# A change to a kernel

A Trainium2 kernel in Tile. Each change is traced through the code before it is run; then its result is given, and at the end why.

## The inputs

From the reference program:

~~~python
D_MODEL = 1024
BATCH = 1
SEQ = 512
DEPTH = 1
CHUNK = 64
N_MEM = 256
HEAD_DIM = 64
FOX_HEADS = 8
CHUNK_HEADS = 8
FOX_WIDTH = FOX_HEADS * HEAD_DIM
CHUNK_WIDTH = CHUNK_HEADS * HEAD_DIM
IN_COLS = 3 * FOX_WIDTH + FOX_HEADS + 3 * CHUNK_WIDTH
Q_BLOCK = 128
LEFT_CHUNKS = 8
REL_CLIP = 128
NUM_REL = CHUNK + REL_CLIP
MEM_HEADS = 4
MEM_HEAD_DIM = D_MODEL // MEM_HEADS
D_FF = -(-8 * D_MODEL // 768) * 256
EPS = 1e-6
NEG_INF = -1e30
kernel_name = "hybrid_fox_chunkrel_memxattn_block"
_drawn_inputs = setup_inputs
def setup_inputs(seed: int = 0) -> dict:
    key = jax.random.key(seed)
    ks = jax.random.split(key, 24)
    def nrm(k, shape, scale):
        return scale * jax.random.normal(k, shape, jnp.float32)
    def gain(k, n):
        return 1.0 + nrm(k, (DEPTH, n), 0.05)
    s_d = D_MODEL ** -0.5
    w_in = jnp.concatenate([
        nrm(ks[0], (DEPTH, D_MODEL, 3 * FOX_WIDTH), s_d),
        nrm(ks[1], (DEPTH, D_MODEL, FOX_HEADS), 0.1 * s_d),
        nrm(ks[2], (DEPTH, D_MODEL, 3 * CHUNK_WIDTH), s_d),
    ], axis=-1)
    b_fgate = jnp.linspace(3.0, 7.0, FOX_HEADS)[None, :] + nrm(ks[3], (DEPTH, FOX_HEADS), 0.3)
    return {
        "x": jax.random.normal(ks[4], (BATCH, SEQ, D_MODEL), jnp.float32),
        "mem": jax.random.normal(ks[5], (BATCH, N_MEM, D_MODEL), jnp.float32),
        "g_mix_pre": gain(ks[6], D_MODEL),
        "w_in": w_in,
        "b_fgate": b_fgate,
        "rel_bias": nrm(ks[7], (DEPTH, CHUNK_HEADS, NUM_REL), 0.5),
        "g_fox_out": gain(ks[8], FOX_WIDTH),
        "g_chunk_out": gain(ks[9], CHUNK_WIDTH),
        "w_out": nrm(ks[10], (DEPTH, D_MODEL, D_MODEL), s_d),
        "g_mix_post": gain(ks[11], D_MODEL),
        "g_mem_pre": gain(ks[12], D_MODEL),
        "g_mem_kv": gain(ks[13], D_MODEL),
        "w_mem_q": nrm(ks[14], (DEPTH, D_MODEL, D_MODEL), s_d),
        "w_mem_kv": nrm(ks[15], (DEPTH, D_MODEL, 2 * D_MODEL), s_d),
        "w_mem_o": nrm(ks[16], (DEPTH, D_MODEL, D_MODEL), s_d),
        "g_mem_post": gain(ks[17], D_MODEL),
        "g_ffn_pre": gain(ks[18], D_MODEL),
        "w_gate_up": nrm(ks[19], (DEPTH, D_MODEL, 2 * D_FF), s_d),
        "w_down": nrm(ks[20], (DEPTH, D_FF, D_MODEL), D_FF ** -0.5),
        "g_ffn_post": gain(ks[21], D_MODEL),
    }
def setup_inputs(seed=0):
    import zlib
    import numpy as np
    out = dict(_drawn_inputs(seed))
    spreads = {}
    factors = {}
    for name, (base, spread) in spreads.items():
        noise = np.random.default_rng([zlib.crc32(name.encode()), seed]).standard_normal(out[name].shape)
        drawn = base * np.exp(spread * noise) if base else spread * noise
        out[name] = __import__('jax').numpy.asarray(drawn.astype(out[name].dtype))
    for name, factor in factors.items():
        out[name] = (out[name] * factor).astype(out[name].dtype)
    return out
~~~

## The kernel

This version passes the check below. Parts that the changes do not touch are left out, as marked.

~~~python
# ... lines 1 to 4 stand in the diff
from concourse._compat import with_exitstack
from concourse.masks import make_identity
F32 = mybir.dt.float32
F32R = mybir.dt.float32r
AF = mybir.ActivationFunctionType
ALU = mybir.AluOpType
AX = mybir.AxisListType
P = 128
SEQ = 512
D = 1024
NT = SEQ // P
KB = D // P
FF = 2816
FB = FF // P
NMEM = 256
EPS = 1e-6
NEG = -1e30
# ... lines 22 to 29 stand in the diff
    tc: tile.TileContext,
    x: bass.AP,
    mem: bass.AP,
# ... lines 33 to 38 stand in the diff
    w_out: bass.AP,
    w_mem_q: bass.AP,
    w_mem_kv: bass.AP,
    w_mem_o: bass.AP,
    w_gate_up: bass.AP,
    w_down: bass.AP,
    out: bass.AP,
):
    nc = tc.nc
    act, dve, pool, pe = nc.scalar, nc.vector, nc.gpsimd, nc.tensor
    cst = ctx.enter_context(tc.tile_pool(name="cst", bufs=1))
    wp = ctx.enter_context(tc.tile_pool(name="wp", bufs=2))
    big = ctx.enter_context(tc.tile_pool(name="big", bufs=1))
    ps = ctx.enter_context(tc.tile_pool(name="ps", bufs=1, space=bass.MemoryType.PSUM))
    BANKS = {"a": 3, "s": 2, "t": 2, "o": 1}
    serial = [0]
    def bank(tag):
        serial[0] += 1
        return ps.tile([P, 512], F32, tag=tag, name=f"ps_{tag}{serial[0]}", bufs=BANKS[tag])
    def f32(ap):
        return ap.bitcast(F32)
    ident = cst.tile([P, P], F32, tag="ident", name="ident")
    make_identity(nc, ident)
    ones = cst.tile([P, 1], F32, tag="ones", name="ones")
    dve.memset(ones, 1.0)
# ... lines 64 to 84 stand in the diff
            r0 = (k0 + j) * P
            nc.sync.dma_start(
# ... lines 87 to 97 stand in the diff
        pe.matmul(dst, sl, mh, start=False, stop=last)
    def rstd_of(ms, n, name):
        r = small(n, name)
# ... lines 101 to 113 stand in the diff
            for kk in range(2):
                for j in range(n):
                    pe.transpose(
                        tp[:, kk * w + j * P : kk * w + (j + 1) * P],
                        scaled[j][:, (k + kk) * P : (k + kk + 1) * P],
                        ident,
                    )
            for kk in range(2):
                c = gc + k + kk
                h = dst_hi[:, k + kk, t0 : t0 + w]
                v = tp[:, kk * w : (kk + 1) * w]
                act.activation(h, v, AF.Copy, scale=gcol(c))
                dve.scalar_tensor_tensor(
                    out=dst_lo[:, k + kk, t0 : t0 + w],
                    in0=v,
                    scalar=gcol(c),
                    in1=f32(h),
# ... lines 131 to 158 stand in the diff
            pl = bp.tile([P, PTW], F32R, tag=f"ptl{b}", name=f"ptl{b}")
            z = slice(3 * PTS + 256, 3 * PTS + 384)
            pool.memset(f32(ph[:, z]), 0.0)
            pool.memset(f32(pl[:, z]), 0.0)
            pts.append((ph, pl))
        def span(t, i):
            if i == 0:
# ... lines 166 to 192 stand in the diff
                    act.activation(t[own, h, :], acc[own, :], AF.Copy, scale=0.125)
                    dve.scalar_tensor_tensor(
                        out=t[other, h, :],
                        in0=acc[own, :],
                        scalar=0.125,
                        in1=f32(t[own, h, :]),
                        op0=ALU.mult,
                        op1=ALU.subtract,
                    )
                q.append(t)
            def fin_k(b, acc):
                t = bp.tile([P, 2, SEQ], F32R, tag="T", name=f"T{name}{b}", bufs=3)
                l = bp.tile([P, SEQ], F32R, tag="L", name=f"L{name}{b}", bufs=3)
                for h, own, other in ((0, H0, H1), (1, H1, H0)):
                    act.copy(t[own, h, :], acc[own, :])
                    dve.tensor_tensor(
                        out=l[own, :], in0=acc[own, :], in1=f32(t[own, h, :]), op=ALU.subtract
                    )
# ... lines 211 to 273 stand in the diff
            dve.tensor_tensor(out=c40[32:40, :], in0=c, in1=f32(c40[0:8, :]), op=ALU.subtract)
            sel = cst.tile([40, 8], F32R, tag="sel", name="sel")
            pool.memset(f32(sel), 0.0)
            for r in (0, 32):
                dve.tensor_scalar(
                    out=sel[r : r + 8, :],
                    in0=ident[r : r + 8, r : r + 8],
# ... lines 281 to 285 left out
            tp = bank("t")
# ... lines 287 to 290 left out
        def fox_bias(h, c40, sel, ct):
            acc = bank("s")
            pe.matmul(acc, sel[:, h : h + 1].to_broadcast([40, P]), c40, start=True, stop=True)
            tiles = []
            for i in range(NT):
                n = (i + 1) * P
                t = bp.tile([P, SEQ], F32, tag="bi", name=f"fb{h}_{i}", bufs=4)
                act.activation(t[:, :n], acc[:, :n], AF.Identity, bias=ct[:, i, h : h + 1])
                pool.affine_select(
                    out=t[:, i * P : n],
                    in_=t[:, i * P : n],
                    pattern=[[-1, P]],
                    compare_op=ALU.is_ge,
                    fill=NEG,
                    base=0,
                    channel_multiplier=1,
                )
                tiles.append(t[:, :n])
            return tiles
        def chunk_bias(h):
            t = bp.tile([P, SEQ], F32, tag="bi", name=f"cb{h}", bufs=4)
            nc.sync.dma_start(t, rel[h])
            pool.memset(t[0:64, SEQ - 64 : SEQ], NEG)
            return [t[:, SEQ - (i + 1) * P :] for i in range(NT)]
        nhead = [0]
        def head(q, kt, kl, v, vh, h, bias, o):
            ph, pl = pts[nhead[0] % 2]
            nhead[0] += 1
            own, other = ((H0, H1), (H1, H0))[h]
            for i in range(NT):
                n = (i + 1) * P
                w = max(n, 256)
                ts = slice(i * P, n)
                s = bank("s")
                pe.matmul(s[:, :w], q[:, h, ts], kt[:, h, :w], start=True, stop=False)
                pe.matmul(s[:, :w], q[own, h, ts], kl[own, :w], start=False, stop=True)
                p = bp.tile([P, SEQ], F32, tag="P", name=f"p{nhead[0]}_{i}", bufs=3)
                nm, sm, rs = small(1, "nm"), small(1, "sm"), small(1, "rc")
                dve.tensor_tensor_reduce(
                    out=p[:, :n],
                    in0=s[:, :n],
                    in1=bias[i],
                    scale=-1.0,
                    scalar=BIG,
                    op0=ALU.add,
                    op1=ALU.min,
                    accum_out=nm,
                )
                act.activation(p[:, :n], p[:, :n], AF.Exp, bias=nm, scale=-1.0, accum_out=sm)
                dve.reciprocal(rs, sm)
                dve.tensor_scalar(out=p[:, :n], in0=p[:, :n], scalar1=rs, scalar2=None, op0=ALU.mult)
                tp = bank("t")
                for k in range(i + 1):
                    pe.transpose(tp[:, k * P : (k + 1) * P], p[:, k * P : (k + 1) * P], ident)
                t3 = tp[:, :n].rearrange("p (k c) -> p k c", c=P)
                act.copy(span(ph, i), t3)
                dve.tensor_tensor(out=span(pl, i), in0=t3, in1=f32(span(ph, i)), op=ALU.subtract)
            acc = bank("o")
            for k in range(NT):
                a = min(k * P, SEQ - 256)
                for m in (ph, pl):
                    pe.matmul(
                        acc[:, a:],
                        v[:, k, vh, :],
                        m[:, k * PTS + a : k * PTS + SEQ],
                        start=k == 0 and m is ph,
                        stop=k == NT - 1 and m is pl,
                    )
# ... lines 359 to 365 stand in the diff
            )
            if first:
# ... lines 368 to 374 stand in the diff
                pe.matmul(ss[:, t : t + 1], sq[:, t * P : (t + 1) * P], ones, start=True, stop=True)
            ms = small(NT, "gms")
            dve.tensor_scalar(
                out=ms, in0=ss[:, :NT], scalar1=1.0 / 512.0, scalar2=None, op0=ALU.mult
# ... lines 379 to 478 stand in the diff
                    cs = slice(b * P, (b + 1) * P)
                    mm3(
                        acc[:, b * 256 : (b + 1) * 256], hi[:, k, cs], lo[:, k, cs],
                        mT[:, 0, k, :], mT[:, 1, k, :], k == 0, k == KB - 1,
                    )
            a3 = acc.rearrange("p (b n) -> p b n", b=2)
            act.copy(kT[:, 0, 2 * c : 2 * c + 2, :], a3)
            dve.tensor_tensor(
# ... lines 487 to 494 stand in the diff
                for k in range(KB):
                    mm3(
                        acc[:, t * 256 : (t + 1) * 256], mT[:, 0, k, ts], mT[:, 1, k, ts],
                        hi[:, k, :], lo[:, k, :], k == 0, k == KB - 1,
                    )
            a3 = acc.rearrange("p (t n) -> p t n", t=2)
# ... lines 501 to 511 stand in the diff
                for k in range(KB):
                    mm3(acc, hi[:, k, cs], lo[:, k, cs], hh_[:, k, :], hl_[:, k, :], k == 0, k == KB - 1)
                act.activation(q[:, 0, b, :], acc, AF.Copy, scale=1.0 / 16.0)
                dve.scalar_tensor_tensor(
                    out=q[:, 1, b, :], in0=acc, scalar=1.0 / 16.0, in1=f32(q[:, 0, b, :]),
                    op0=ALU.mult, op1=ALU.subtract,
                )
            p = cp.tile([P, NT, NMEM], F32, tag="xp", name=f"xp{h}", bufs=2)
            for i in range(0, NT, 2):
                s = bank("s")
                for j in range(2):
                    ts = slice((i + j) * P, (i + j + 1) * P)
# ... lines 524 to 528 left out
                nm, sm, rs = small(2, "xnm"), small(2, "xsm"), small(2, "xrs")
# ... lines 530 to 532 left out
                for j in range(2):
                    act.activation(
                        p[:, i + j, :], s[:, j * 256 : (j + 1) * 256], AF.Exp,
                        bias=nm[:, j : j + 1], accum_out=sm[:, j : j + 1],
                    )
                dve.reciprocal(rs, sm)
                tp = bank("t")
# ... lines 540 to 550 left out
                cs = slice(i * P, (i + 2) * P)
                act.copy(pt[:, 0, :, cs], t3)
                dve.tensor_tensor(out=pt[:, 1, :, cs], in0=t3, in1=f32(pt[:, 0, :, cs]), op=ALU.subtract)
            for b in range(2):
                acc = bank("o")
                cs = slice((2 * h + b) * P, (2 * h + b + 1) * P)
                for k in range(2):
                    mm3(
                        acc, vm[:, 0, k, cs], vm[:, 1, k, cs], pt[:, 0, k, :], pt[:, 1, k, :],
                        k == 0, k == 1,
                    )
                act.copy(oTh[:, 2 * h + b, :], acc)
# ... lines 563 to 577 stand in the diff
                        hi, lo = w[k // 4]
                        mm3(
                            acc, oTh[:, k, ts], oTl[:, k, ts], hi[:, k % 4, :], lo[:, k % 4, :],
# ... lines 581 to 602 stand in the diff
                    cs = slice(b * P, (b + 1) * P)
                    for acc, wh_, wl_ in ((accs[b][0], ghi, glo), (accs[b][1], uhi, ulo)):
                        for k in range(KB):
                            mm3(
                                acc[:, piece[0] : piece[1]], wh_[:, k, cs], wl_[:, k, cs],
                                fh[:, k, piece[0] : piece[1]], fl[:, k, piece[0] : piece[1]],
                                k == 0, k == KB - 1,
                            )
            for b in range(2):
                j = 2 * u + b
                ga, ua = accs[b]
                s = fp.tile([P, SEQ], F32, tag="e0", name=f"silu{j}", bufs=1)
                act.activation(s, ga, AF.Silu)
# ... lines 616 to 626 stand in the diff
            def down(t, k0, n, hi, lo):
                ts = slice(t * P, (t + 1) * P)
                for k in range(n):
                    mm3(
                        accs[t], gh[:, k0 + k, ts], gl[:, k0 + k, ts], hi[:, k, :], lo[:, k, :],
# ... lines 632 to 641 stand in the diff
                yt = yd[:, t, cs]
                if half == 0:
                    act.activation(yt, accs[t], AF.Square, scale=1.0 / 32.0, accum_out=ss0[:, t : t + 1])
                    dve.tensor_tensor(out=yt, in0=accs[t], in1=gb3[:, cs], op=ALU.mult)
                    if t == NT - 1:
                        dve.tensor_scalar(out=ss0, in0=ss0, scalar1=EPS, scalar2=None, op0=ALU.add)
# ... lines 648 to 662 left out
def kernel(**inputs):
# ... lines 664 to 666 left out
    from concourse import mybir as _mybir
    from concourse.bass_utils import run_bass_kernel_spmd as _run
    def col(name):
        v = _np.asarray(inputs[name])[0]
        return _np.ascontiguousarray(v.reshape(-1, P).T)
    rb = _np.asarray(inputs["rel_bias"])[0]
    row = _np.concatenate(
# ... lines 674 to 685 stand in the diff
    )
    arrs = [
        _np.asarray(inputs["x"])[0],
        _np.asarray(inputs["mem"])[0],
# ... lines 690 to 695 stand in the diff
    ] + [_np.asarray(inputs[n])[0] for n in _WEIGHTS]
    nc = _bacc.Bacc("TRN2", target_bir_lowering=False, num_devices=1)
    feeds, args = {}, []
    for i, a in enumerate(arrs):
        a = _np.ascontiguousarray(a)
        feeds[f"in_{i}_dram"] = a
        args.append(
            nc.dram_tensor(f"in_{i}_dram", a.shape, _mybir.dt.from_np(a.dtype), kind="ExternalInput").ap()
        )
    args.append(nc.dram_tensor("out_0_dram", (SEQ, D), _mybir.dt.float32, kind="ExternalOutput").ap())
# ... lines 706 to 709 left out
~~~

## The check

Each version is built for the chip and then run in the instruction-level simulator with its race detector on. The run must end, and the outputs must be finite and agree with the reference within bounds. A version can fail by a data race, a semaphore race, a deadlock, NaN or inf, wrong values, a read of memory that it has not written, or a refusal by the build. The simulator fills memory that was never written with NaN and refuses most reads of bytes that still belong to an earlier tile. Tile gives a tile its slot at its first write; tiles of one tag take their slots in the order in which the code first writes them, while other ready work may be reordered; a deadlock over slots is found when the kernel is built.

## Change 1, to the kernel above

~~~diff
--- before.py
+++ after.py
@@ -1,4 +1,4 @@
-from contextlib import ExitStack
+from contextlib import ExitStack, contextmanager
 import concourse.bass as bass
 import concourse.tile as tile
 from concourse import mybir
@@ -22,8 +22,8 @@
 BIG = 3.0e38
 PTS = 384
 PTW = 3 * PTS + 512
-G_MIX, G_MEMQ, G_MEMKV, G_FFN, G_FOX, G_CHK, B_F = 0, 8, 16, 24, 32, 36, 40
-NG = 41
+G_MEMQ, G_MEMKV, G_FFN, G_FOX, G_CHK, B_F = 0, 8, 16, 24, 28, 32
+NG = 40
 @with_exitstack
 def hybrid_block_kernel(
     ctx: ExitStack,
@@ -33,6 +33,7 @@
     w_in: bass.AP,
     rel: bass.AP,
     gains: bass.AP,
+    g_mix_pre: bass.AP,
     g_mix_post: bass.AP,
     g_mem_post: bass.AP,
     g_ffn_post: bass.AP,
@@ -64,21 +65,28 @@
     mhalf = cst.tile([P, NT], F32, tag="mhalf", name="mhalf")
     dve.memset(mhalf, -0.5)
     gn = cst.tile([P, NG], F32, tag="gn", name="gn")
-    nc.scalar.dma_start(gn, gains)
     def gcol(c):
         return gn[:, c : c + 1]
     def small(n, name):
         serial[0] += 1
-        return cst.tile([P, n], F32, tag="small", name=f"{name}{serial[0]}", bufs=24)
-    def load_unit(w, k0, nkb, c0, ncol, dst=None):
-        serial[0] += 1
-        u = serial[0]
+        return cst.tile([P, n], F32, tag="small" if n <= NT else "wide", name=f"{name}{serial[0]}", bufs=24 if n <= NT else 4)
+    @contextmanager
+    def later(n):
+        tc.cur_priority += n
+        try:
+            yield
+        finally:
+            tc.cur_priority -= n
+    units = []
+    loaded = []
+    def load_unit(w, k0, nkb, c0, ncol, dst=None, between=None):
+        u = len(loaded)
         if dst is None:
             hi = wp.tile([P, nkb, ncol], F32R, tag="hi", name=f"hi{u}", bufs=2)
             lo = wp.tile([P, nkb, ncol], F32R, tag="lo", name=f"lo{u}", bufs=2)
         else:
-            hi, lo = dst
-        step = max(1, 1024 // ncol)
+            hi, lo = dst()
+        step = nkb if nkb * ncol <= 1024 else 4 if ncol < 512 else 2
         for j in range(0, nkb, step):
             n = min(step, nkb - j)
             raw = wp.tile([P, n, ncol], F32, tag="raw", name=f"raw{u}_{j}", bufs=3)
@@ -87,11 +95,20 @@
                 raw,
                 w[r0 : r0 + n * P, c0 : c0 + ncol].rearrange("(k p) n -> p k n", p=P),
             )
+            if between is not None and j == 0:
+                between()
             act.copy(hi[:, j : j + n, :], raw)
             dve.tensor_tensor(
                 out=lo[:, j : j + n, :], in0=raw, in1=f32(hi[:, j : j + n, :]), op=ALU.subtract
             )
-        return hi, lo
+        loaded.append((hi, lo))
+    used = [0]
+    def unit(ahead=1):
+        n = used[0]
+        used[0] += 1
+        while len(loaded) < min(n + 1 + ahead, len(units)):
+            load_unit(*units[len(loaded)])
+        return loaded[n]
     def mm3(dst, sh, sl, mh, ml, first, last):
         pe.matmul(dst, sh, mh, start=first, stop=False)
         pe.matmul(dst, sh, ml, start=False, stop=False)
@@ -101,13 +118,13 @@
         dve.tensor_scalar(out=r, in0=ms, scalar1=EPS, scalar2=None, op0=ALU.add)
         pool.tensor_tensor(out=r, in0=r, in1=mhalf[:, :n], op=ALU.pow)
         return r
-    def pre_norm(srcs, scaled, gc, dst_hi, dst_lo, t0):
-        n = len(srcs)
-        for s, xs in zip(srcs, scaled):
-            ms = small(1, "ms")
-            act.activation(xs, s, AF.Square, scale=1.0 / 32.0, accum_out=ms)
-            r = rstd_of(ms, 1, "rs")
-            dve.tensor_scalar(out=xs, in0=s, scalar1=r, scalar2=None, op0=ALU.mult)
+    def pre_stats(s, xs, junk=None):
+        ms = small(1, "ms")
+        act.activation(xs if junk is None else junk, s, AF.Square, scale=1.0 / 32.0, accum_out=ms)
+        r = rstd_of(ms, 1, "rs")
+        dve.tensor_scalar(out=xs, in0=s, scalar1=r, scalar2=None, op0=ALU.mult)
+    def pre_turn(scaled, gc, dst_hi, dst_lo, t0):
+        n = len(scaled)
         w = n * P
         for k in range(0, KB, 2):
             tp = bank("t")
@@ -131,28 +148,75 @@
                     op0=ALU.mult,
                     op1=ALU.subtract,
                 )
+    def bcast(g):
+        return bass.AP(g.tensor, g.offset, [[0, P], [1, D]])
+    def post_norm(y, gb, junk, xin, xout):
+        ms = small(1, "pms")
+        act.activation(junk, y, AF.Square, scale=1.0 / 32.0, accum_out=ms)
+        r = rstd_of(ms, 1, "prs")
+        dve.tensor_tensor(out=y, in0=y, in1=gb, op=ALU.mult)
+        dve.scalar_tensor_tensor(
+            out=xout, in0=y, scalar=r, in1=xin, op0=ALU.mult, op1=ALU.add
+        )
+    fox_order = (1, 0)
+    for side in range(2):
+        for g in fox_order if side == 0 else (0, 1):
+            c = (0, 1544)[side] + 256 * g
+            n = 264 if (side, g) == (0, 1) else 256
+            units += [(w_in, 0, KB, c + 1024, n), (w_in, 0, KB, c, 256), (w_in, 0, KB, c + 512, 256)]
+    units += [(w_out, 0, 4, 0, 512), (w_out, 0, 4, 512, 512)]
+    units += [(w_mem_kv, 0, KB, c * 256, 256) for c in range(4)]
+    units += [(w_out, 4, 4, 0, 512), (w_out, 4, 4, 512, 512)]
+    units += [(w_mem_kv, 0, KB, c * 256, 256) for c in range(4, 8)]
+    units += [(w_mem_q, 0, KB, c * 256, 256) for c in range(4)]
+    wo_tiles = []
+    units += [
+        (w_mem_o, 0, 4, 0, 512),
+        (w_mem_o, 4, 4, 0, 512),
+        (w_mem_o, 0, KB, 512, 512, lambda: wo_tiles[0]),
+    ]
+    for u in range(FB // 2):
+        units += [(w_gate_up, 0, KB, u * 256, 256), (w_gate_up, 0, KB, FF + u * 256, 256)]
+    groups = [(0, 4), (4, 4), (8, 4), (12, 4), (16, 4), (20, 2)]
+    for half in range(2):
+        units += [(w_down, k0, n, half * 512, 512) for k0, n in groups]
     hTh = big.tile([P, KB, SEQ], F32R, tag="sA", name="hTh")
     hTl = big.tile([P, KB, SEQ], F32R, tag="sB", name="hTl")
+    ox = ctx.enter_context(tc.tile_pool(name="ox", bufs=1))
     with tc.tile_pool(name="mix", bufs=1, reuse_waits="tile") as bp:
-        xin = []
-        for half in range(2):
-            xt = bp.tile([P, 2, D], F32, tag=("och", "ocl")[half], name=f"xin{half}")
-            xs = bp.tile([P, 2, D], F32, tag=("ofh", "ofl")[half], name=f"xsc{half}")
-            for j in range(2):
-                t = half * 2 + j
-                (nc.sync if j == 0 else nc.scalar).dma_start(xt[:, j, :], x[t * P : (t + 1) * P, :])
-            xin.append((xt, xs))
-        wf = bp.tile([P, KB, 8], F32, tag="wf", name="wf")
-        nc.scalar.dma_start(wf, w_in[:, 1536:1544].rearrange("(k p) n -> p k n", p=P))
-        wf2 = bp.tile([P, KB, 40], F32R, tag="wf2", name="wf2")
-        pool.memset(f32(wf2), 0.0)
-        act.copy(wf2[:, :, 0:8], wf)
-        dve.tensor_tensor(out=wf2[:, :, 32:40], in0=wf, in1=f32(wf2[:, :, 0:8]), op=ALU.subtract)
-        for half in range(2):
-            xt, xs = xin[half]
-            pre_norm(
-                [xt[:, 0, :], xt[:, 1, :]], [xs[:, 0, :], xs[:, 1, :]], G_MIX, hTh, hTl, half * 256
-            )
+        xt = ox.tile([P, NT, D], F32, tag="x1", name="xt")
+        xs = ox.tile([P, NT, D], F32, tag="x2", name="xs")
+        grow = bp.tile([1, D], F32, tag="T", name="grow", bufs=3)
+        row1 = bp.tile([1, P], F32, tag="o", name="row1", bufs=2)
+        dve.memset(row1, 1.0)
+        nc.sync.dma_start(xt[:, 0, :], x[0:P, :])
+        nc.sync.dma_start(grow, bass.AP(g_mix_pre.tensor, g_mix_pre.offset, [[D, 1], [1, D]]))
+        load_unit(*units[0], between=lambda: nc.sync.dma_start(xt[:, 1, :], x[P : 2 * P, :]))
+        for t in (2, 3):
+            nc.sync.dma_start(xt[:, t, :], x[t * P : (t + 1) * P, :])
+        nc.gpsimd.dma_start(gn, gains)
+        gb0 = [bank("s"), bank("s")]
+        for j in range(2):
+            pe.matmul(gb0[j], row1, grow[:, j * 512 : (j + 1) * 512], start=True, stop=True)
+        for t in range(NT):
+            ms = small(1, "ms")
+            act.activation(xs[:, t, :], xt[:, t, :], AF.Square, scale=1.0 / 32.0, accum_out=ms)
+            r = rstd_of(ms, 1, "rs")
+            for k in range(0, KB, 4):
+                ks = slice(k * P, (k + 4) * P)
+                dve.scalar_tensor_tensor(
+                    out=xs[:, t, ks], in0=xt[:, t, ks], scalar=r, in1=gb0[k // 4],
+                    op0=ALU.mult, op1=ALU.mult,
+                )
+                tp = bank("t")
+                for j in range(4):
+                    pe.transpose(tp[:, j * P : (j + 1) * P], xs[:, t, (k + j) * P : (k + j + 1) * P], ident)
+                t4 = tp.rearrange("p (k c) -> p k c", k=4)
+                h = hTh[:, k : k + 4, t * P : (t + 1) * P]
+                act.copy(h, t4)
+                dve.tensor_tensor(
+                    out=hTl[:, k : k + 4, t * P : (t + 1) * P], in0=t4, in1=f32(h), op=ALU.subtract
+                )
         pts = []
         for b in range(2):
             ph = bp.tile([P, PTW], F32R, tag=f"pth{b}", name=f"pth{b}")
@@ -166,27 +230,40 @@
                 return t[:, 0:P].rearrange("p (k c) -> p k c", k=1)
             a = t[:, i * P : i * P + PTS * i + P]
             return bass.AP(a.tensor, a.offset, [list(a.ap[0]), [PTS, i + 1], [1, P]])
-        def proj_blocks(c0, finish, split=False):
-            hi, lo = load_unit(w_in, 0, KB, c0, 256)
-            accs = [bank("a"), bank("a")]
-            for piece in ((0, 256), (256, 512)) if split else ((0, 512),):
-                for b in range(2):
-                    for k in range(KB):
-                        cs = slice(b * P, (b + 1) * P)
-                        mm3(
-                            accs[b][:, piece[0] : piece[1]],
-                            hi[:, k, cs],
-                            lo[:, k, cs],
-                            hTh[:, k, piece[0] : piece[1]],
-                            hTl[:, k, piece[0] : piece[1]],
-                            k == 0,
-                            k == KB - 1,
-                        )
+        def proj_blocks(finish):
+            hi, lo = unit()
             for b in range(2):
-                finish(b, accs[b])
+                acc = bank("a")
+                cs = slice(b * P, (b + 1) * P)
+                for k in range(KB):
+                    mm3(acc, hi[:, k, cs], lo[:, k, cs], hTh[:, k, :], hTl[:, k, :], k == 0, k == KB - 1)
+                finish(b, acc)
         H0, H1 = slice(0, 64), slice(64, 128)
-        def group_proj(qc, kc, vc, name, split):
+        z = cst.tile([P, NT, 8], F32, tag="z", name="z")
+        def group_proj(name):
             q, kt, kl = [], [], []
+            v = bp.tile([P, NT, 4, 128], F32R, tag="V", name=f"V{name}", bufs=2)
+            hi, lo = unit()
+            n = hi.shape[2]
+            acc = None
+            for t in range(NT):
+                ts = slice(t * P, (t + 1) * P)
+                if n > 256 or t % 2 == 0:
+                    acc = bank("a")
+                a = acc[:, :n] if n > 256 or t % 2 == 0 else acc[:, 256:]
+                for k in range(KB):
+                    mm3(a, hTh[:, k, ts], hTl[:, k, ts], hi[:, k, :], lo[:, k, :], k == 0, k == KB - 1)
+                if n > 256:
+                    a4, vt = a[:, :256].rearrange("p (h d) -> p h d", h=4), v[:, t]
+                    dve.tensor_tensor(
+                        out=z[:, t, :], in0=a[:, 256:264], in1=gn[:, B_F : B_F + 8], op=ALU.add
+                    )
+                elif t % 2:
+                    a4, vt = acc.rearrange("p (t h d) -> p t h d", t=2, h=4), v[:, t - 1 : t + 1]
+                else:
+                    continue
+                act.copy(vt[..., 0:64], a4)
+                dve.tensor_tensor(out=vt[..., 64:128], in0=a4, in1=f32(vt[..., 0:64]), op=ALU.subtract)
             def fin_q(b, acc):
                 t = bp.tile([P, 2, SEQ], F32R, tag="Q", name=f"Q{name}{b}", bufs=3)
                 for h, own, other in ((0, H0, H1), (1, H1, H0)):
@@ -211,63 +288,31 @@
                     act.copy(t[other, h, :], acc[own, :])
                 kt.append(t)
                 kl.append(l)
-            proj_blocks(qc, fin_q, split)
-            proj_blocks(kc, fin_k, split)
-            hi, lo = load_unit(w_in, 0, KB, vc, 256)
-            v = bp.tile([P, NT, 4, 128], F32R, tag="V", name=f"V{name}", bufs=2)
-            for t in range(0, NT, 2):
-                acc = bank("a")
-                for j in range(2):
-                    ts = slice((t + j) * P, (t + j + 1) * P)
-                    for k in range(KB):
-                        mm3(
-                            acc[:, j * 256 : (j + 1) * 256],
-                            hTh[:, k, ts],
-                            hTl[:, k, ts],
-                            hi[:, k, :],
-                            lo[:, k, :],
-                            k == 0,
-                            k == KB - 1,
-                        )
-                a4 = acc.rearrange("p (t h d) -> p t h d", t=2, h=4)
-                act.copy(v[:, t : t + 2, :, 0:64], a4)
-                dve.tensor_tensor(
-                    out=v[:, t : t + 2, :, 64:128],
-                    in0=a4,
-                    in1=f32(v[:, t : t + 2, :, 0:64]),
-                    op=ALU.subtract,
-                )
+            proj_blocks(fin_q)
+            proj_blocks(fin_k)
             return q, kt, kl, v
         def forget_gate():
-            acc = bank("s")
-            n = 2 * KB
-            for j in range(n):
-                k = j // 2
-                pe.matmul(
-                    acc[:40, :], wf2[:, k, :], (hTh, hTl)[j % 2][:, k, :], start=j == 0, stop=j == n - 1
-                )
-            def tmp(name, tag="bi", bufs=4):
-                return bp.tile([P, SEQ], F32, tag=tag, name=name, bufs=bufs)[0:8, :]
-            z = tmp("fz")
-            act.activation(z, acc[32:40, :], AF.Identity, bias=gn[0:8, B_F : B_F + 1])
-            dve.tensor_tensor(out=z, in0=z, in1=acc[0:8, :], op=ALU.add)
-            e = tmp("fe")
-            act.activation(e, z, AF.Abs)
+            def tmp(name):
+                return small(NT * 8, name)
+            z2 = z.rearrange("p t h -> p (t h)")
+            e, u, d = tmp("fe"), tmp("fu"), tmp("fd")
+            act.activation(e, z2, AF.Abs)
             act.activation(e, e, AF.Exp, scale=-1.0)
-            u = tmp("fu")
             dve.tensor_scalar(out=u, in0=e, scalar1=1.0, scalar2=None, op0=ALU.add)
-            d = tmp("fd")
             dve.tensor_scalar(out=d, in0=u, scalar1=-1.0, scalar2=None, op0=ALU.add)
             dve.tensor_tensor(out=e, in0=e, in1=d, op=ALU.subtract)
             dve.reciprocal(d, u)
             dve.tensor_tensor(out=e, in0=e, in1=d, op=ALU.mult)
             act.activation(u, u, AF.Ln)
             dve.tensor_tensor(out=e, in0=e, in1=u, op=ALU.add)
-            dve.scalar_tensor_tensor(out=z, in0=z, scalar=0.0, in1=e, op0=ALU.min, op1=ALU.subtract)
-            zero = tmp("fzero", "P", 3)
+            dve.scalar_tensor_tensor(out=z2, in0=z2, scalar=0.0, in1=e, op0=ALU.min, op1=ALU.subtract)
+            tz = bank("t")
+            for t in range(NT):
+                pe.transpose(tz[0:8, t * P : (t + 1) * P], z[:, t, :], ident)
+            zero = bp.tile([P, SEQ], F32, tag="P", name="fzero", bufs=3)[0:8, :]
             pool.memset(zero, 0.0)
-            c = tmp("fc", "P", 3)
-            dve.tensor_tensor_scan(out=c, data0=z, data1=zero, initial=0.0, op0=ALU.add, op1=ALU.add)
+            c = bp.tile([P, SEQ], F32, tag="P", name="fc", bufs=3)[0:8, :]
+            dve.tensor_tensor_scan(out=c, data0=tz[0:8, :], data1=zero, initial=0.0, op0=ALU.add, op1=ALU.add)
             c40 = bp.tile([40, SEQ], F32R, tag="c40", name="c40")
             pool.memset(f32(c40), 0.0)
             act.copy(c40[0:8, :], c)
@@ -359,7 +404,7 @@
             tmp = bp.tile([P, SEQ], F32, tag="ot", name=f"ot{nhead[0]}", bufs=1)
             act.copy(tmp[own, :], acc[other, :])
             dve.tensor_tensor(out=o[own, :], in0=acc[own, :], in1=tmp[own, :], op=ALU.add)
-        def pair_out(o, gc, oh, ol, sq, first):
+        def pair_out(o, gc, oh, ol, sq, first, total):
             act.activation(oh, o, AF.Copy, scale=gcol(gc))
             dve.scalar_tensor_tensor(
                 out=ol, in0=o, scalar=gcol(gc), in1=f32(oh), op0=ALU.mult, op1=ALU.subtract
@@ -368,7 +413,7 @@
                 pool.tensor_tensor(out=sq, in0=o, in1=o, op=ALU.mult)
             else:
                 pool.tensor_tensor(out=o, in0=o, in1=o, op=ALU.mult)
-                pool.tensor_tensor(out=sq, in0=sq, in1=o, op=ALU.add)
+                pool.tensor_tensor(out=total, in0=sq, in1=o, op=ALU.add)
         def group_rs(sq, name):
             ss = bank("t")
             for t in range(NT):
@@ -379,100 +424,64 @@
             )
             return rstd_of(ms, NT, name)
         gate = None
-        sides = []
+        oh = ol = None
+        sqs = []
         rs_g = []
-        for side in range(2):
-            oh = bp.tile([P, 4, SEQ], F32R, tag=("ofh", "och")[side], name=f"oh{side}")
-            ol = bp.tile([P, 4, SEQ], F32R, tag=("ofl", "ocl")[side], name=f"ol{side}")
-            sq = bp.tile([P, SEQ], F32, tag="sq", name=f"sq{side}", bufs=1)
-            base = (0, 1544)[side]
-            for g in range(2):
-                c = base + 256 * g
-                if gate is None:
-                    gate = forget_gate()
-                q, kt, kl, v = group_proj(
-                    c, c + 512, c + 1024, f"{side}{g}", side == 0 and g == 0
-                )
-                for b in range(2):
-                    pr = 2 * g + b
-                    o = bp.tile([P, SEQ], F32, tag="o", name=f"o{side}{pr}", bufs=2)
-                    for h in range(2):
-                        hh = 2 * pr + h
-                        bias = fox_bias(hh, *gate) if side == 0 else chunk_bias(hh)
-                        head(q[b], kt[b], kl[b], v, 2 * b + h, h, bias, o)
-                    pair_out(o, (G_FOX, G_CHK)[side] + pr, oh[:, pr, :], ol[:, pr, :], sq, pr == 0)
-            sides.append((oh, ol))
-            rs_g.append(group_rs(sq, f"rsg{side}"))
+        order = [(0, g) for g in fox_order] + [(1, 0), (1, 1)]
+        for n, (side, g) in enumerate(order):
+            q, kt, kl, v = group_proj(f"{side}{g}")
+            if n == 3:
+                mT = big.tile([P, 2, KB, NMEM], F32R, tag="sB", name="mT")
+                mj = bp.tile([P, D], F32, tag="T", name="mj", bufs=3)
+                mm = bp.tile([P, 2, D], F32, tag="V", name="mm", bufs=2)
+                msc = [mm[:, j, :] for j in range(2)]
+                for j in range(2):
+                    nc.gpsimd.dma_start(msc[j], mem[j * P : (j + 1) * P, :])
+                    pre_stats(msc[j], msc[j], mj)
+            if n == 0:
+                gate = forget_gate()
+                oh = ox.tile([P, 8, SEQ], F32R, tag="x1", name="oh")
+                ol = ox.tile([P, 8, SEQ], F32R, tag="x2", name="ol")
+            if n % 2 == 0:
+                sqs.append(bp.tile([P, SEQ], F32, tag="sq", name=f"sq{side}", bufs=1))
+            if n == 2:
+                rs_g.append(group_rs(sqs[0], "rsg0"))
+            for b in range(2):
+                pr = 2 * g + b
+                o = bp.tile([P, SEQ], F32, tag="o", name=f"o{side}{pr}", bufs=2)
+                for h in range(2):
+                    hh = 2 * pr + h
+                    bias = fox_bias(hh, *gate) if side == 0 else chunk_bias(hh)
+                    head(q[b], kt[b], kl[b], v, 2 * b + h, h, bias, o)
+                pair_out(
+                    o, (G_FOX, G_CHK)[side] + pr, oh[:, 4 * side + pr, :], ol[:, 4 * side + pr, :],
+                    sqs[side], n % 2 == 0 and b == 0, sqs[side],
+                )
+        with later(-350):
+            pre_turn(msc, G_MEMKV, mT[:, 0], mT[:, 1], 0)
         mix = big.tile([P, NT, D], F32, tag="sA", name="mix")
         for half in range(2):
-            hi, lo = load_unit(w_out, 0, 4, half * 512, 512)
+            hi, lo = unit()
             for t in range(NT):
                 acc = bank("a")
                 for k in range(4):
                     ts = slice(t * P, (t + 1) * P)
-                    mm3(
-                        acc, sides[0][0][:, k, ts], sides[0][1][:, k, ts],
-                        hi[:, k, :], lo[:, k, :], k == 0, k == 3,
-                    )
+                    mm3(acc, oh[:, k, ts], ol[:, k, ts], hi[:, k, :], lo[:, k, :], k == 0, k == 3)
                 act.activation(
                     mix[:, t, half * 512 : (half + 1) * 512], acc, AF.Copy, scale=rs_g[0][:, t : t + 1]
                 )
-        xr = big.tile([P, NT, D], F32, tag="sB", name="xr")
-        for t in range(NT):
-            nc.sync.dma_start(xr[:, t, :], x[t * P : (t + 1) * P, :])
-        for half in range(2):
-            hi, lo = load_unit(w_out, 4, 4, half * 512, 512)
-            for t in range(NT):
-                acc = bank("a")
-                for k in range(4):
-                    ts = slice(t * P, (t + 1) * P)
-                    mm3(
-                        acc, sides[1][0][:, k, ts], sides[1][1][:, k, ts],
-                        hi[:, k, :], lo[:, k, :], k == 0, k == 3,
-                    )
-                m = mix[:, t, half * 512 : (half + 1) * 512]
-                dve.scalar_tensor_tensor(
-                    out=m, in0=acc, scalar=rs_g[1][:, t : t + 1], in1=m, op0=ALU.mult, op1=ALU.add
-                )
-    def post_norm(y, t, gb, junk):
-        ms = small(1, "pms")
-        act.activation(junk, y, AF.Square, scale=1.0 / 32.0, accum_out=ms)
-        r = rstd_of(ms, 1, "prs")
-        dve.tensor_tensor(out=y, in0=y, in1=gb, op=ALU.mult)
-        dve.scalar_tensor_tensor(
-            out=xr[:, t, :], in0=y, scalar=r, in1=xr[:, t, :], op0=ALU.mult, op1=ALU.add
-        )
-    def bcast(g):
-        return bass.AP(g.tensor, g.offset, [[0, P], [1, D]])
+        with later(150):
+            rs_g.append(group_rs(sqs[1], "rsg1"))
     with tc.tile_pool(name="cross", bufs=1, reuse_waits="tile") as cp:
-        qt0 = cp.tile([P, 2, 2, SEQ], F32R, tag="q", name="qt0", bufs=2)
-        early = cp.tile([P, 4, D], F32, tag="oTh", name="early")
-        gb, mraw, xs0 = early[:, 0, :], early[:, 1:3, :], early[:, 3, :]
-        hh_ = cp.tile([P, KB, SEQ], F32R, tag="hh", name="hTh2")
-        hl_ = cp.tile([P, KB, SEQ], F32R, tag="hl", name="hTl2")
-        mT = cp.tile([P, 2, KB, NMEM], F32R, tag="oTl", name="mT")
+        gb = cp.tile([P, D], F32, tag="xp", name="gb", bufs=2)
+        junk = cp.tile([P, D], F32, tag="xp", name="junk", bufs=2)
         kT = cp.tile([P, 2, KB, NMEM], F32R, tag="kT", name="kT")
         vm = cp.tile([P, 2, 2, D], F32R, tag="vm", name="vm")
-        pt = cp.tile([P, 2, 2, SEQ], F32R, tag="pt", name="pt")
-        nc.sync.dma_start(gb, bcast(g_mix_post))
-        nc.sync.dma_start(mraw, mem.rearrange("(t p) d -> p t d", p=P))
-        pre_norm(
-            [mraw[:, 0, :], mraw[:, 1, :]],
-            [
-                cp.tile([P, D], F32, tag="xp", name=f"ms{j}", bufs=2)
-                for j in range(2)
-            ],
-            G_MEMKV, mT[:, 0], mT[:, 1], 0,
-        )
-        for half in range(2):
-            xs = [mix[:, half * 2 + j, :] for j in range(2)]
-            for j in range(2):
-                post_norm(xs[j], half * 2 + j, gb, xs0)
-            pre_norm(
-                [xr[:, half * 2 + j, :] for j in range(2)], xs, G_MEMQ, hh_, hl_, half * 256
-            )
+        hh_ = cp.tile([P, KB, SEQ], F32R, tag="hh", name="hTh2")
+        nc.gpsimd.dma_start(gb, bcast(g_mix_post))
+        xo = cp.tile([P, NT, D], F32, tag="oTl", name="xo")
         for c in range(4):
-            hi, lo = load_unit(w_mem_kv, 0, KB, c * 256, 256)
+            hi, lo = unit()
             acc = bank("a")
             for b in range(2):
                 for k in range(KB):
@@ -487,8 +496,29 @@
                 out=kT[:, 1, 2 * c : 2 * c + 2, :], in0=a3,
                 in1=f32(kT[:, 0, 2 * c : 2 * c + 2, :]), op=ALU.subtract,
             )
+        for t in range(NT):
+            nc.gpsimd.dma_start(xo[:, t, :], x[t * P : (t + 1) * P, :])
+        for half in range(2):
+            hi, lo = unit()
+            for t in range(NT):
+                acc = bank("a")
+                for k in range(4):
+                    ts = slice(t * P, (t + 1) * P)
+                    mm3(acc, oh[:, 4 + k, ts], ol[:, 4 + k, ts], hi[:, k, :], lo[:, k, :], k == 0, k == 3)
+                m = mix[:, t, half * 512 : (half + 1) * 512]
+                dve.scalar_tensor_tensor(
+                    out=m, in0=acc, scalar=rs_g[1][:, t : t + 1], in1=m, op0=ALU.mult, op1=ALU.add
+                )
+                if half == 1 and t % 2:
+                    for j in (t - 1, t):
+                        post_norm(mix[:, j, :], gb, junk, xo[:, j, :], mix[:, j, :])
+                        pre_stats(mix[:, j, :], xo[:, j, :])
+        hl_ = ox.tile([P, KB, SEQ], F32R, tag="x2", name="hTl2")
+        qq = ox.tile([P, 2, 2, 2, SEQ], F32R, tag="x1", name="qq")
+        for half in range(2):
+            pre_turn([xo[:, 2 * half + j, :] for j in range(2)], G_MEMQ, hh_, hl_, half * 256)
         for c in range(4):
-            hi, lo = load_unit(w_mem_kv, 0, KB, D + c * 256, 256)
+            hi, lo = unit()
             acc = bank("a")
             for t in range(2):
                 ts = slice(t * P, (t + 1) * P)
@@ -501,11 +531,12 @@
             cs = slice(c * 256, (c + 1) * 256)
             act.copy(vm[:, 0, :, cs], a3)
             dve.tensor_tensor(out=vm[:, 1, :, cs], in0=a3, in1=f32(vm[:, 0, :, cs]), op=ALU.subtract)
+        pt = cp.tile([P, 2, 2, SEQ], F32R, tag="pt", name="pt")
         oTh = cp.tile([P, KB, SEQ], F32R, tag="oTh", name="oTh")
         oTl = cp.tile([P, KB, SEQ], F32R, tag="oTl", name="oTl")
         for h in range(4):
-            hi, lo = load_unit(w_mem_q, 0, KB, h * 256, 256)
-            q = qt0 if h == 0 else cp.tile([P, 2, 2, SEQ], F32R, tag="q", name=f"qt{h}", bufs=2)
+            hi, lo = unit()
+            q = qq[:, h % 2]
             for b in range(2):
                 acc = bank("a")
                 cs = slice(b * P, (b + 1) * P)
@@ -563,15 +594,25 @@
                 dve.tensor_tensor(
                     out=oTl[:, 2 * h + b, :], in0=acc, in1=f32(oTh[:, 2 * h + b, :]), op=ALU.subtract
                 )
-        y = big.tile([P, NT, D], F32, tag="sA", name="y")
-        w0 = [load_unit(w_mem_o, 4 * j, 4, 0, 512) for j in range(2)]
-        wh = cp.tile([P, KB, 512], F32R, tag="hh", name="woh")
-        wl = cp.tile([P, KB, 512], F32R, tag="hl", name="wol")
-        load_unit(w_mem_o, 0, KB, 512, 512, dst=(wh, wl))
+        xr = mix
+        y = big.tile([P, NT, D], F32, tag="sB", name="y")
+        gb2 = cp.tile([P, D], F32, tag="xp", name="gb2", bufs=2)
+        junk2 = cp.tile([P, D], F32, tag="xp", name="junk2", bufs=2)
+        nc.gpsimd.dma_start(gb2, bcast(g_mem_post))
+        wo_tiles.append(
+            (
+                cp.tile([P, KB, 512], F32R, tag="hh", name="woh"),
+                cp.tile([P, KB, 512], F32R, tag="kT", name="wol"),
+            )
+        )
+        w0 = [unit(0), unit(0)]
+        wh, wl = unit()
         w1 = [(wh[:, 0:4], wl[:, 0:4]), (wh[:, 4:8], wl[:, 4:8])]
-        for tp_ in range(2):
+        fh = ox.tile([P, KB, SEQ], F32R, tag="x1", name="fh")
+        fl = ox.tile([P, KB, SEQ], F32R, tag="x2", name="fl")
+        for pair in range(2):
             for half, w in enumerate((w0, w1)):
-                for t in (2 * tp_, 2 * tp_ + 1):
+                for t in (2 * pair, 2 * pair + 1):
                     acc = bank("a")
                     ts = slice(t * P, (t + 1) * P)
                     for k in range(KB):
@@ -581,22 +622,17 @@
                             k == 0, k == KB - 1,
                         )
                     act.copy(y[:, t, half * 512 : (half + 1) * 512], acc)
+            for t in (2 * pair, 2 * pair + 1):
+                post_norm(y[:, t, :], gb2, junk2, xr[:, t, :], xr[:, t, :])
+                pre_stats(xr[:, t, :], y[:, t, :])
+            with later(120):
+                pre_turn([y[:, 2 * pair + j, :] for j in range(2)], G_FFN, fh, fl, pair * 256)
     with tc.tile_pool(name="ffn", bufs=1, reuse_waits="tile") as fp:
         gh = fp.tile([P, FB, SEQ], F32R, tag="gh", name="gh")
         gl = fp.tile([P, FB, SEQ], F32R, tag="gl", name="gl")
-        fh = fp.tile([P, KB, SEQ], F32R, tag="fh", name="fh")
-        fl = fp.tile([P, KB, SEQ], F32R, tag="fl", name="fl")
-        gb2 = fp.tile([P, D], F32, tag="e0", name="gb2")
-        nc.sync.dma_start(gb2, bcast(g_mem_post))
-        for half in range(2):
-            xs = [y[:, half * 2 + j, :] for j in range(2)]
-            for j in range(2):
-                junk = fp.tile([P, D], F32, tag="e1", name=f"fj{half}{j}")
-                post_norm(xs[j], half * 2 + j, gb2, junk)
-            pre_norm([xr[:, half * 2 + j, :] for j in range(2)], xs, G_FFN, fh, fl, half * 256)
         for u in range(FB // 2):
-            ghi, glo = load_unit(w_gate_up, 0, KB, u * 256, 256)
-            uhi, ulo = load_unit(w_gate_up, 0, KB, FF + u * 256, 256)
+            ghi, glo = unit()
+            uhi, ulo = unit()
             accs = [(bank("a"), bank("s")) for _ in range(2)]
             for piece in ((0, 256), (256, 512)) if u == 0 else ((0, 512),):
                 for b in range(2):
@@ -616,11 +652,10 @@
                 dve.tensor_tensor(out=s, in0=s, in1=ua, op=ALU.mult)
                 act.copy(gh[:, j, :], s)
                 dve.tensor_tensor(out=gl[:, j, :], in0=s, in1=f32(gh[:, j, :]), op=ALU.subtract)
-        yd = big.tile([P, NT, D], F32, tag="sA", name="yd")
+        yd = big.tile([P, NT, D], F32, tag="sB", name="yd")
         gb3 = fp.tile([P, D], F32, tag="e1", name="gb3")
-        nc.sync.dma_start(gb3, bcast(g_ffn_post))
+        nc.gpsimd.dma_start(gb3, bcast(g_ffn_post))
         ss0 = small(NT, "fss0")
-        groups = [(0, 4), (4, 4), (8, 4), (12, 4), (16, 4), (20, 2)]
         for half in range(2):
             cs = slice(half * 512, (half + 1) * 512)
             accs = [bank(tag) for tag in (("a", "a", "a", "o"), ("s", "s", "t", "t"))[half]]
@@ -632,10 +667,10 @@
                         k0 + k == 0, k0 + k == FB - 1,
                     )
             for k0, n in groups[:4]:
-                hi, lo = load_unit(w_down, k0, n, half * 512, 512)
+                hi, lo = unit()
                 for t in range(NT):
                     down(t, k0, n, hi, lo)
-            last = [load_unit(w_down, k0, n, half * 512, 512) for k0, n in groups[4:]]
+            last = [unit(0), unit(0)]
             for t in range(NT):
                 for (k0, n), (hi, lo) in zip(groups[4:], last):
                     down(t, k0, n, hi, lo)
@@ -674,12 +709,11 @@
         [_np.repeat(rb[:, 191:], 384, 1), rb[:, 190::-1], _np.repeat(rb[:, :1], 64, 1)], 1
     )
     rel = _np.stack([row[:, P - 1 - r : P - 1 - r + SEQ] for r in range(P)], 1)
-    bf = _np.zeros((P, 1), _np.float32)
-    bf[:8, 0] = _np.asarray(inputs["b_fgate"])[0]
+    bf = _np.repeat(_np.asarray(inputs["b_fgate"]), P, 0)
     gains = _np.concatenate(
         [
             col(n)
-            for n in ("g_mix_pre", "g_mem_pre", "g_mem_kv", "g_ffn_pre", "g_fox_out", "g_chunk_out")
+            for n in ("g_mem_pre", "g_mem_kv", "g_ffn_pre", "g_fox_out", "g_chunk_out")
         ]
         + [bf],
         1,
@@ -690,6 +724,7 @@
         _np.asarray(inputs["w_in"])[0],
         rel,
         gains,
+        _np.asarray(inputs["g_mix_pre"])[0],
         _np.asarray(inputs["g_mix_post"])[0],
         _np.asarray(inputs["g_mem_post"])[0],
         _np.asarray(inputs["g_ffn_post"])[0],
~~~

### Trace

1. Hunks in order.
- Imports: `contextmanager`.
- Constants: `G_MIX` dropped, `G_*` and `B_F` reassigned, `NG` 41 to 40.
- Signature: new `g_mix_pre`.
- Helpers: the `gn` DMA moves; `small` gains tag "wide" (bufs 4); `later` shifts `tc.cur_priority`; `load_unit` appends to `loaded`, with a new `step`; `unit(ahead)` prefetches into tags "hi"/"lo" (bufs 2).
- `pre_norm` is split into `pre_stats` and `pre_turn`.
- `units` list, pool `ox` (tags x1, x2), `grow`, `row1`, `gb0` in two "s" banks, new x norm loop.
- `group_proj`: V first, 264 columns for the gate, tile `z`.
- `forget_gate`: works on `z` [P, 4, 8], transposes into a "t" bank.
- `pair_out` gains `total`.
- Head loop: new `order`, `mT` in "sB", `oh`/`ol` in `ox`.
- Cross pool: `gb`, `junk`, `xo`, `hl_`, `qq`, `wo_tiles`, `xr = mix`, `y` in "sB".
- FFN: `fh`/`fl` from `ox`, `yd` in "sB", `unit()` calls.
- Host: `bf` repeated over 128 rows, `g_mix_pre` leaves `gains` and is fed separately.

2. The constants line, which runs at import:
`G_MEMQ, G_MEMKV, G_FFN, G_FOX, G_CHK, B_F = 0, 8, 16, 24, 28, 32`.
The old line had seven names and seven values. The new one has six names: G_MEMQ, G_MEMKV, G_FFN, G_FOX, G_CHK, B_F. It has six values: 0, 8, 16, 24, 28, 32. The unpacking succeeds.

3. Do the offsets match the host `gains`? Columns: g_mem_pre 8 (0..7), g_mem_kv 8 (8..15), g_ffn_pre 8 (16..23), g_fox_out 4 (24..27), g_chunk_out 4 (28..31). `b_fgate` is [1, 8], so `repeat(..., P, 0)` gives [128, 8] at 32..39. The total is 40 = `NG`. The feed order `gains, g_mix_pre, g_mix_post` matches the signature.

4. Production against consumption of `units`.
- Entries 0..11: per group V, Q, K. `group_proj` calls `unit()` for V, then `proj_blocks(fin_q)`, then `proj_blocks(fin_k)`. `order` is (0,1), (0,0), (1,0), (1,1), as in the list.
- Unit 0: c = 256, columns 1280..1543, of which 1536..1543 are the gate. `a[:, 256:264]` is that slice, so `z` is written at n == 0 before `forget_gate`.
- 12, 13: w_out rows 0..511. 14..17: mem K. 18, 19: w_out rows 512..1023. 20..23: mem V (c·256 = 1024..1792). 24..27: mem q. 28..30: w_mem_o. 31..52: gate/up. 53..64: w_down.
- Consumption in the code follows the same sequence.

5. Can the prefetch deadlock over the two "hi"/"lo" slots? `unit()` for n loads through n+1, which needs the slot of n−1.
- In single-unit loops all readers of n−1 are already traced, so the slot frees.
- w_mem_o: `unit()` for 27 loads 28, `unit(0)` loads 29, and `unit()` for 30 loads 30 (into `wo_tiles[0]`, appended just before) and 31. Unit 31 waits for 28. The matmuls on 28 need only oTh, oTl, 28, 29 and "a" banks, whose evacuation `act.copy(y...)` is independent of 31. Tile may reorder ready work, so the waiting copy does not block it.
- FFN: `ghi = unit()` (31) loads 32, which waits for 29. `uhi = unit()` (32) loads 33, which waits for 31 while 31 and 32 are read. Their readers do not depend on 33, and the "raw" slots that 33 holds are not needed by loaded units.
- w_down: `unit()` for 56 loads 57, `unit(0)` loads 58 after 56's readers. For half 1, `unit()` for 59 loads 59 and 60 after the readers of 57 and 58.
No data cycle appears in these lines.

6. Single-slot tags.
- x1: xt, oh, qq, fh. `oh` is first written in `pair_out` after the norm loop; `qq` after the last `oh[:, 4 + k]` read; `fh` after the q reads.
- x2: xs, ol, hl_, fl, in the same way.
- sB: hTl, mT, y, yd. `mT` is first written in `pre_turn(msc, ...)`, after the last `group_proj` read hTl. `later(-350)` raises priority only, and hTl's readers do not need mT.
- sA: hTh, then mix, which lives on as `xr`. That is why `yd` moved to sB; `y` is released after the last `pre_turn`.
- oTl: xo, then oTl, whose first write follows the `pre_turn` of xo.
- xp (2): gb, junk, p0..p3, gb2, junk2. gb and junk end before p0.
- hh and kT: woh and wol are written by unit 30 after the h loop.

7. Multi-slot tags at n == 3.
- "T" (3): grow, eight K tiles, then mj. T110, T111 and mj fill three slots once T100 and T101 are released by the n == 2 heads.
- "V" (2): V11 and mm. mm waits for V10, whose readers are the n == 2 heads.
- "wide" (4): fe, fu, fd. Lines 281 to 290, which make `ct`, are left out.
- "small" (24): `rsg0` is made at n == 2 and read only in the `mix` loop, while hundreds of nm/sm/rc tiles pass. In the old code rsg0 had the same span across side 1. Tile draws slots from a free pool, so one held slot leaves 23.
- "sq" (1): sq1's first write follows `group_rs(sqs[0])`, traced at n == 2 before the b loop.

8. PSUM groups. With n = 264 each t takes its own bank, 264 ≤ 512 columns. With n = 256, t even writes `acc[:, :256]` and finishes before t odd starts on `acc[:, 256:]`. The Trainium skill, "PSUM — Partial Sum Buffer", states that a first matmul clears bits and leaves data, so the finished half survives. `gb0` holds both "s" banks through the norm loop, which uses only "t".

9. Operand legality.
- `scalar_tensor_tensor(in0=xt, scalar=r, in1=gb0[...])` has one PSUM tensor input.
- The scan reads `tz[0:8, :]` from PSUM and `zero` from SBUF; all four 128-column blocks of `tz` are written by the transposes.
- `pe.matmul(gb0[j], row1, grow...)` has both operands on partition 0 with K = 1, fp32.
- The GpSimd DMAs are plain fp32 copies into SBUF.
- `vt[..., 0:64]` uses an ellipsis and `hi.shape[2]`; the Trainium skill does not say whether an access pattern accepts the ellipsis.

10. In-place forms. `pre_stats(msc[j], msc[j], mj)` squares into `mj`, so the source survives. `post_norm(mix, gb, junk, xo, mix)` gives mix = y·gb·r + x, then `pre_stats(mix, xo)` overwrites xo with the normed value. At half == 1, t = 1, tiles 0 and 1 have both halves. `first` is `n % 2 == 0 and b == 0`, the first pair traced on each side. `rs_g` is [rsg0, rsg1].

11. Space per partition, KiB. wp: hi 2×8.25, lo 2×8.25 (8·264·4 = 8448 B), raw 3×4.125, total 45.375. big 32, ox 32, cst about 3. Persistent: about 112.4.
- mix pool: T 12, L 6, Q 12, V 16, pth/ptl 4×6.5 = 26, bi 8, P 6, o 4, ot 2, sq 2, c40 2: 96, giving about 208.4.
- cross: xp 8, kT 16, vm 16, hh 16, oTl 16, oTh 16, pt 8: 96, the same total.
- ffn: 88 + 2 + 4 = 94.

12. In bytes: wp 46464, big 32768, ox 32768, pool 98304, sum 210304. cst: ident 512, ones 32, mhalf 32, gn 160, small 24×32 = 768, wide 512, z 128, sel 32, about 2176. Step 11's 3 KiB was too high. The total is about 212480. The Trainium skill, "SBUF — State Buffer", gives about 208 KiB usable, 212992 B. A few hundred bytes remain, before `ct` from the omitted lines (128 B by its index shape).

13. No certain fault was found. The riskiest access is the write of unit 31 into unit 28's slot while 28 and 29 are live; it closes because the `mm3` on `w0` depends on nothing from 31. Next is the SBUF margin of a few hundred bytes. Both would show as build failures, a slot deadlock or no space. The forecast is a pass.

Verdict before the run: it passes the check (chance of passing: 57 in 100).

### Result

The version passed the check.

## Why change 1 passed

A near version deadlocked:

~~~text
DeadlockException: Deadlock detected!
Tile msc1_2451 (needed by I-2452, InstDMACopy from kernel.py::423) is waiting for a slot of tag 'Q' of pool 'mix' (bufs=3); all of that tag's slots are held by Q110_2331, Q111_2361, msc0_2443.
Tile ps_s325_2494 (needed by I-2495, InstMatmult from kernel.py::355) is waiting for a slot of tag 's' of pool 'ps' (bufs=2); all of that tag's slots are held by ps_s315_2463, ps_s320_2478.
Tile hi16_3039 (needed by I-3043, InstTensorCopy from kernel.py::91) is waiting for a slot of tag 'hi' of pool 'wp' (bufs=2); all of that tag's slots are held by hi14_2860, hi15_2978.
[cut]
~~~

From that version to this one (the hunks that bear on the fault; 16 others are left out):

~~~diff
--- before.py
+++ after.py
@@ -417,11 +432,11 @@
             q, kt, kl, v = group_proj(f"{side}{g}")
             if n == 3:
-                msc = []
+                mT = big.tile([P, 2, KB, NMEM], F32R, tag="sB", name="mT")
                 mj = bp.tile([P, D], F32, tag="T", name="mj", bufs=3)
+                mm = bp.tile([P, 2, D], F32, tag="V", name="mm", bufs=2)
+                msc = [mm[:, j, :] for j in range(2)]
                 for j in range(2):
-                    m = bp.tile([P, D], F32, tag="Q", name=f"msc{j}", bufs=3)
-                    nc.sync.dma_start(m, mem[j * P : (j + 1) * P, :])
-                    pre_stats(m, m, mj)
-                    msc.append(m)
+                    nc.gpsimd.dma_start(msc[j], mem[j * P : (j + 1) * P, :])
+                    pre_stats(msc[j], msc[j], mj)
             if n == 0:
                 gate = forget_gate()
~~~

The weak place is the staging of `mem` at `n == 3`, traced between `group_proj` and that group's heads. The line that keeps it right is `mm = bp.tile([P, 2, D], F32, tag="V", name="mm", bufs=2)`. Both row blocks share one tile. Its slot is the previous group's V tile, read only by heads traced earlier, so the wait ends without help from later code.

The near version made two tiles with `tag="Q"`, `bufs=3`. The message shows Q110, Q111 and msc0 holding all three slots while msc1 waits. Q110 is released only by heads traced after msc1's `pre_stats`.

The message does not name the link that closes the cycle. It is likely tag "small". By the check's rule, tiles of one tag are first written in code order. The head's `accum_out=nm` therefore follows the `ms` of msc1, which needs msc1's data. The printed names fit this: `head` takes five serials per `i`, so ps_s315, ps_s320 and ps_s325 are three score banks of one head. The first two are never drained, and the third waits for one of two "s" slots. The hi16 wait is likely downstream. The printed hunk also makes `mT` here and moves the `mem` DMA from `nc.sync` to `nc.gpsimd`; neither changes who holds tag "Q".

The deciding rule comes from the check and the message. The build finds this deadlock; the chip was not run.

The trace in hindsight. Step 7 decided it: "mm waits for V10, whose readers are the n == 2 heads". It did not say why a wait on a later reader would be dangerous here, which is likely the write order in "small". Step 13 ranked unit 31 as riskiest, while the near version's first reported wait is at this staging.

Step 7 has one false count: "hundreds of nm/sm/rc tiles pass". It is 8 heads × 4 × 3 = 96.

The pass settles the SBUF margin (212480 B before `ct`, of about 208 KiB, recounted), the prefetch slots, and `vt[..., 0:64]` with `hi.shape[2]`. Step 12 had to take the size of `ct` from its index shape, because the lines that make it are left out. Step 6 assumed that `later` changes priority only. Step 7's free-pool remark rested on builder behaviour.

To carry over. When a change borrows an existing tag for a new tile in the middle of a loop, count the tiles of that tag live at its first write against `bufs`. If it must wait, check that the holder's readers are traced earlier, since later readers may queue behind the new tile's work through another shared tag.
